# A change to a kernel

A Trainium2 kernel in raw Bass for eight cores. Each change is traced through the code before it is run; then its result is given, and at the end why.

## The inputs

From the reference program:

~~~python
D_MODEL = 1024
BATCH = 1
SEQ = 512
DEPTH = 1
MEM_LEN = 256
EPS = 1e-6
ROPE_THETA = 10000.0
HG_HEADS = 4
HG_DK = 128
HG_DV = 128
HG_WIDTH = HG_HEADS * HG_DK
HG_CHUNK = 64
DSA_HEADS = 8
DSA_Q_LORA = 256
DSA_KV_LORA = 128
DSA_NOPE = 64
DSA_ROPE = 32
DSA_VDIM = 64
DSA_WIDTH = DSA_HEADS * DSA_VDIM
IDX_HEADS = 8
IDX_DIM = 64
TOPK_MAX = 256
Q_BLOCK = 128
MEM_HEADS = 4
MEM_DH = 128
MEM_WIDTH = MEM_HEADS * MEM_DH
D_FF = 4 * D_MODEL
N_BRANCH = 3
IN_SPLITS = (HG_WIDTH, HG_WIDTH, HG_WIDTH, HG_WIDTH,
             DSA_Q_LORA, DSA_KV_LORA, DSA_ROPE, IDX_DIM, IDX_HEADS,
             MEM_WIDTH,
             N_BRANCH * D_MODEL)
IN_WIDTH = sum(IN_SPLITS)
kernel_name = 'hybrid_hgrn2_dsa_memxattn_block'
_drawn_inputs = setup_inputs
def setup_inputs(seed: int = 0) -> dict:
    key = jax.random.key(seed)
    ks = jax.random.split(key, 32)
    f32 = jnp.float32
    def nrm(k, shape, fan_in):
        return jax.random.normal(k, shape, f32) * fan_in ** -0.5
    def gain(k, shape):
        return 1.0 + 0.05 * jax.random.normal(k, shape, f32)
    L = DEPTH
    return {
        'x': jax.random.normal(ks[0], (BATCH, SEQ, D_MODEL), f32),
        'mem': jax.random.normal(ks[1], (BATCH, MEM_LEN, D_MODEL), f32),
        'attn_norm_w': gain(ks[2], (L, D_MODEL)),
        'w_in': nrm(ks[3], (L, D_MODEL, IN_WIDTH), D_MODEL),
        'hgrn_lower_bounds': 0.5 * jax.random.normal(ks[4], (L + 1, HG_WIDTH), f32),
        'hgrn_out_norm_w': gain(ks[5], (L, HG_WIDTH)),
        'dsa_q_norm_w': gain(ks[6], (L, DSA_Q_LORA)),
        'dsa_kv_norm_w': gain(ks[7], (L, DSA_KV_LORA)),
        'dsa_kidx_norm_w': gain(ks[8], (L, IDX_DIM)),
        'dsa_w_uq': nrm(ks[9], (L, DSA_Q_LORA, DSA_HEADS, DSA_NOPE), DSA_Q_LORA),
        'dsa_w_qr': nrm(ks[10], (L, DSA_Q_LORA, DSA_HEADS, DSA_ROPE), DSA_Q_LORA),
        'dsa_w_uk': nrm(ks[11], (L, DSA_HEADS, DSA_NOPE, DSA_KV_LORA), DSA_NOPE),
        'dsa_w_uv': nrm(ks[12], (L, DSA_HEADS, DSA_KV_LORA, DSA_VDIM), DSA_KV_LORA),
        'dsa_w_qidx': nrm(ks[13], (L, DSA_Q_LORA, IDX_HEADS, IDX_DIM), DSA_Q_LORA),
        'mem_norm_w': gain(ks[14], (L, D_MODEL)),
        'w_mem_kv': nrm(ks[15], (L, D_MODEL, 2 * MEM_WIDTH), D_MODEL),
        'w_br_hgrn': nrm(ks[16], (L, HG_WIDTH, D_MODEL), HG_WIDTH),
        'w_br_dsa': nrm(ks[17], (L, DSA_WIDTH, D_MODEL), DSA_WIDTH),
        'w_br_mem': nrm(ks[18], (L, MEM_WIDTH, D_MODEL), MEM_WIDTH),
        'w_out': nrm(ks[19], (L, D_MODEL, D_MODEL), D_MODEL),
        'mlp_norm_w': gain(ks[20], (L, D_MODEL)),
        'w_mlp_up': nrm(ks[21], (L, D_MODEL, D_FF), D_MODEL),
        'w_mlp_down': nrm(ks[22], (L, D_FF, D_MODEL), D_FF),
        'final_norm_w': gain(ks[23], (D_MODEL,)),
    }
def setup_inputs(seed=0):
    import zlib
    import numpy as np
    out = dict(_drawn_inputs(seed))
    spreads = {}
    factors = {'hgrn_out_norm_w': 15.557,
     'dsa_q_norm_w': 3.111,
     'dsa_kv_norm_w': 5.195,
     'dsa_kidx_norm_w': 3.577,
     'mem_norm_w': 8.0,
     'mlp_norm_w': 3.957}
    for name, (base, spread) in spreads.items():
        noise = np.random.default_rng([zlib.crc32(name.encode()), seed]).standard_normal(out[name].shape)
        drawn = base * np.exp(spread * noise) if base else spread * noise
        out[name] = __import__('jax').numpy.asarray(drawn.astype(out[name].dtype))
    for name, factor in factors.items():
        out[name] = (out[name] * factor).astype(out[name].dtype)
    return out
~~~

## The kernel

This version passes the check below. Parts that the changes do not touch are left out, as marked.

~~~python
from contextlib import ExitStack
import numpy as np
from concourse import mybir
CORES = 8
P = 128
D = 1024
T = 512
M = 256
Q = T // CORES
KT, TT, MT = D // P, T // P, M // P
EPS = 1e-6
H = 4
HP = H // 2
LEVELS = [32, 16, 8, 4, 2, 1]
NL = len(LEVELS)
DH = 8
JH = DH // 2
NOPE, ROPE, VD, LAT, QL, IDX = 64, 32, 64, 128, 256, 64
QK = IDX + ROPE
TOPK = 128
ROUNDS = TOPK // 8
SM = QL + DH + LAT + QK
# ... lines 23 to 27 left out
NEG = -1.0e30
TAKEN = -3.0e38
GROUPS = 4
N = 512
V_ATTN, V_MEM, V_MLP, V_LB = 0, KT, 2 * KT, 3 * KT
N_COLS = 3 * KT + 2 * H
R_Q, R_KV, R_KI, R_HG = 0, QL, QL + LAT, QL + LAT + IDX
# ... lines 35 to 44 stand in the diff
             ("PT", 0), ("mO",), ("PT", 1), ("pv", 0), ("PT", 2), ("pv", 1),
# ... lines 46 to 49 left out
UNITS_OF = {"sm": 1, "hf": 1, "proj": 2, "km": 1, "vm": 1, "mq": 2, "hqg": 4, "hv": 1, "gate": 4, "br": 2,
            "out": 4, "up": 4, "down": 4}
WIDTH_OF = {"sm": KT // 2 * SM, "proj": N_PROJ}
SPLIT = ("sm", "hf", "km", "vm", "hv")
SPREAD_OVER_TWO = {"sm": TT, "vm": MT, "hv": TT}
# ... lines 55 to 60 left out
SLOTS = 8
# ... lines 62 to 75 stand in the diff
        return [("qir",), ("qn",)]
# ... lines 77 to 81 left out
    for step in PE_ORDER:
        for key in banks_of(step):
# ... lines 84 to 90 left out
def last_bank(step):
    if step[0] == "pv":
        return ("pv",) if step[1] == JH - 1 else None
    if step[0] == "down":
        return ("down",) if step[1] == GROUPS - 1 else None
    if step[0] in SPREAD_OVER_TWO:
        return (step[0], SPREAD_OVER_TWO[step[0]] - 1) if step[1] == 1 else None
    return banks_of(step)[-1]
def unit_table():
    units, first, counted = [], {}, 0
    for step in PE_ORDER:
        first[step] = len(units)
        count = UNITS_OF.get(step[0], 0)
# ... lines 104 to 110 left out
def split_table(units):
    halves, counted = [], 0
    for n, (step, _, signal) in enumerate(units):
        if step[0] in ("hf", "km"):
            halves += [(n, 0, ("full", banks_of(step)[0])), (n, 1, signal)]
        elif step[0] in SPLIT:
# ... lines 117 to 123 stand in the diff
    UNITS, FIRST = unit_table()
    HALVES = split_table(UNITS)
    top = [-(-nc.sbuf_base // 32) * 32]
    def region(size):
        at = top[0]
        top[0] += -(-size // 32) * 32
        return at
    def place(name, shape, at=None, dt=f32):
        size = int(np.prod(shape[1:])) * 4
        return nc.alloc_sbuf_tensor_at(name, shape, dt, offset=region(size) if at is None else at)
    RING_AT = [region(UNIT * 4) for _ in range(SLOTS)]
    HI_AT = region(UNIT * 4)
# ... lines 136 to 144 left out
    col = place("col", [P, N_COLS])
    stat = place("stat", [P, 192])
    XH_AT, XL_AT = region(16384), region(16384)
    x_hi = place("x_hi", [P, KT, T], XH_AT, r32)
# ... lines 149 to 155 stand in the diff
    prob = place("prob", [P, JH, T], XS_AT)
# ... lines 157 to 163 stand in the diff
    mn_hi = place("mn_hi", [P, KT, M], MH_AT, r32)
    mn_lo = place("mn_lo", [P, KT, M], ML_AT, r32)
    lev = place("lev", [P, NL, H * Q], KV_AT)
    kmT = place("kmT", [P, H, M], KV_AT)
    vm = place("vm", [P, MT, H * P], KV_AT + 4096)
    lat = place("lat", [P, TT, NLAT])
    ckvT = place("ckvT", [P, T])
    kirT = place("kirT", [QK, T])
    cqT = place("cqT", [P, 2, Q])
    qiT = place("qiT", [QK, JH * P])
    qrT = place("qrT", [QK, JH * P])
    qnT = place("qnT", [P, JH * NOPE])
# ... lines 176 to 186 left out
    qr = place("qr", [P, JH, QK], QX_AT + 4096)
# ... lines 188 to 194 stand in the diff
    olatT = place("olatT", [P, JH * P], RELU_AT)
    final_row = place("final_row", [P, N], RELU_AT + 2048)
    WORK_AT, BIAS_AT = region(2048), region(2048)
    work = place("work", [P, T], WORK_AT)
    x_rb = place("x_rb", [P, T], BIAS_AT)
    bias = place("bias", [P, T], BIAS_AT)
    obT = place("obT", [P, JH, Q], BIAS_AT)
    HG_AT = region(13312)
# ... lines 203 to 209 left out
    mP = place("mP", [P, HP, M], HG_AT + 3072)
# ... lines 211 to 213 left out
    S = place("S", [P, H * P], HG_AT + 9216)
# ... lines 215 to 219 left out
    u = place("u", [P, 2, N], HG_AT + 6144)
# ... lines 221 to 227 stand in the diff
    gated = place("gated", [P, N], GATE_AT + 8192)
# ... lines 229 to 250 stand in the diff
        turn_of.append(uses[s])
    ident, fold = cst[:, 0:P], cst[:, P:2 * P]
    st = [0]
    def stats(n):
        st[0] += n
        return stat[:, st[0] - n:st[0]]
# ... lines 257 to 263 stand in the diff
    lbx = stats(6 * H)
    c0, c1, c2, c3 = stats(H), stats(H), stats(H), stats(H)
    w_raw, w_idx = stats(DH), stats(JH)
    m_max, m_nb, m_sum, m_inv = stats(HP), stats(HP), stats(HP), stats(HP)
# ... lines 268 to 272 left out
        at = (h % HP) * P + (h // HP) * Q
# ... lines 274 to 277 left out
    with ctx:
        bank = [ctx.enter_context(nc.psum_tensor(f"bank{n}", [P, N], f32)) for n in range(BANKS)]
        def sem(name):
            return ctx.enter_context(nc.semaphore(name))
        bank_full = [sem(f"bank_full{n}") for n in range(BANKS)]
        bank_taken = [sem(f"bank_taken{n}") for n in range(BANKS)]
        slot_in = [sem(f"slot_in{s}") for s in range(len(slots))]
        unit_used, split_done, second_hi, second_split, half_used = (
# ... lines 286 to 299 stand in the diff
        f_ready, log_f_ready, summed, decayed, kd_ready = (
            sem("f_ready"), sem("log_f_ready"), sem("summed"), sem("decayed"), sem("kd_ready"))
        lev_diff, lev_exp, lev_ready, A_ready, qd_ready = (
            sem("lev_diff"), sem("lev_exp"), sem("lev_ready"), sem("A_ready"), sem("qd_ready"))
# ... lines 304 to 310 left out
        def full(e, key):
            n, fills, _, _ = TURN[key]
            e.wait_ge(bank_full[n], fills)
        def taken(e, key):
            n, _, _, after = TURN[key]
            e.wait_ge(bank_taken[n], after)
        def used(e, signal):
# ... lines 318 to 323 stand in the diff
            at, side, _ = HALVES[n]
            width = WIDTH_OF.get(UNITS[at][0][0], UNIT) // 2
            cs = slice(side * width, (side + 1) * width)
            return slots[slot_of[at]][:, cs], w_hi[n % 2][:, 0:width], w_lo[slot_of[at]][:, cs]
        def bank_of(key):
            return bank[TURN[key][0]]
        def take(instruction, key):
            instruction.then_inc(bank_taken[TURN[key][0]], 1)
        block = ctx.enter_context(nc.Block())
        @block.sync
        def _(sp):
            def load(n):
                s = slot_of[n]
                if before[n]:
# ... lines 338 to 355 stand in the diff
                    sp.dma_start(rk[:], rope_k.rearrange("p (t c) -> p t c", t=TT)).then_inc(const_in, 16)
                    sp.dma_start(rq[:], rope_q).then_inc(const_in, 16)
# ... lines 358 to 368 stand in the diff
                load(n)
            sp.wait_ge(res_ready, 1)
            sp.dma_start(out, res[:]).then_inc(stored, 16)
            sp.wait_ge(stored, 16)
        @block.gpsimd
        def _(pool):
            count = [0]
            def link(instruction):
                count[0] += 1
                instruction.then_inc(pool_step, 1)
                pool.wait_ge(pool_step, count[0])
# ... lines 380 to 394 stand in the diff
                    pool.tensor_tensor(lo, whole, hi.bitcast(f32), ALU.subtract).then_inc(split_done, 1)
                halves_split[0] += count
            def gates_of_forgetting(h):
                pool.wait_ge(forget_made, h + 1)
                pool.tensor_scalar(b[:, h, :], k[:, h, :], c1[:, h:h + 1], c0[:, h:h + 1], ALU.mult,
                                   ALU.add).then_inc(f_ready, 1)
                pool.wait_ge(f_ready, h + 1)
                link(pool.tensor_scalar(ko[:, own(h)], k[:, h, 0:Q], c3[:, h:h + 1], c2[:, h:h + 1], ALU.mult, ALU.add))
# ... lines 403 to 419 stand in the diff
            gates_of_forgetting(3)
# ... lines 421 to 427 left out
        def _(pe):
            def free(key):
                n, _, before_, _ = TURN[key]
                if before_:
                    pe.wait_ge(bank_taken[n], before_)
            def filled(instruction, key):
                instruction.then_inc(bank_full[TURN[key][0]], 1)
# ... lines 435 to 438 left out
            def tell(instruction, signal):
# ... lines 440 to 442 left out
                else:
                    instruction.then_inc(unit_used if kind == "used" else half_used, 1)
            def done_with(instruction, step, n):
                tell(instruction, UNITS[FIRST[step] + n][2])
# ... lines 447 to 456 stand in the diff
                pe.matmul(out_ap, l_hi, r_lo, start=False, stop=False)
# ... lines 458 to 493 left out
            def transposes(key, sources):
                free(key)
                for n, src in enumerate(sources):
                    rows_, width = src.shape[0], src.shape[1]
                    last = pe.transpose(bank_of(key)[0:width, n * rows_:(n + 1) * rows_], src, ident[0:rows_, 0:rows_])
                filled(last, key)
# ... lines 500 to 510 left out
            def sparse_out():
# ... lines 512 to 514 left out
                for h in range(DH):
                    c = (h % JH) * P + (h // JH) * Q
# ... lines 517 to 543 stand in the diff
                                c = SM_FROM if name == "sm" and t else 0
# ... lines 545 to 547 left out
                                if kx == KT - 1 and t < len(keys) - 1:
# ... lines 549 to 564 stand in the diff
                        free(key)
                        h_part, l_part, signal = split_weights(step, n)
# ... lines 567 to 754 left out
        def _(act):
            count = [0]
            def link(instruction):
                count[0] += 1
                instruction.then_inc(act_step, 1)
                act.wait_ge(act_step, count[0])
            def copy(dst, key, src=None, scale=1.0):
                full(act, key)
                take(act.activation(dst, bank_of(key)[:] if src is None else src, ACT.Copy, scale=scale), key)
            def root(dst, ms, done):
# ... lines 765 to 785 stand in the diff
                full(act, ("sm", t))
# ... lines 787 to 793 left out
            for t in range(TT):
                taken(act, ("sm", t))
                link(act.activation(junk_act[:, 0:LAT], lat[:, t, 0:LAT], ACT.Square, scale=LAT ** -0.5,
                                    accum_out=s_ms[:, 1 + t:2 + t]))
                link(act.activation(junk_act[:, 0:IDX], lat[:, t, LAT:LAT + IDX], ACT.Square, scale=IDX ** -0.5,
# ... lines 799 to 807 stand in the diff
                taken(act, ("hf", h))
                act.activation(k[:, h, :], k[:, h, :], ACT.Tanh, scale=0.5).then_inc(forget_made, 1)
# ... lines 810 to 819 left out
            gate_tanh(2)
# ... lines 821 to 826 stand in the diff
                full(act, ("sc", j))
# ... lines 828 to 843 left out
            copy(qT[:], ("qT",), bank_of(("qT",))[:, 0:H * Q])
# ... lines 845 to 852 stand in the diff
            gate_tanh(1)
# ... lines 854 to 866 left out
            copy(mqT[:], ("mqT",), bank_of(("mqT",))[:, 0:HP * P])
# ... lines 868 to 877 stand in the diff
                act.activation(prob[:, j, :], prob[:, j, :], ACT.Exp, bias=d_max[:, j:j + 1],
                               accum_out=d_sum[:, j:j + 1]).then_inc(d_exped, 1)
# ... lines 880 to 913 left out
        def _(dve):
            count = [0]
            def link(instruction):
                count[0] += 1
                instruction.then_inc(dve_step, 1)
                dve.wait_ge(dve_step, count[0])
            def refine(rs, ms):
                sq = newton[:, 0:rs.shape[-1]]
                link(dve.reciprocal(rs, rs))
                link(dve.tensor_tensor(sq, rs, rs, ALU.mult))
# ... lines 924 to 962 stand in the diff
            dve.wait_ge(s_root, 1)
            link(refine(s_rs, s_ms))
            dve.wait_ge(const_in, 80)
# ... lines 966 to 983 left out
            link(rotate(kir[:, :, 0:IDX], lat[:, :, LAT:LAT + IDX], rk[:, :, 0:IDX], rk[:, :, IDX:2 * IDX],
# ... lines 985 to 994 stand in the diff
# ... lines 995 to 1002 left out
                take(dve.tensor_tensor(k[:, h, :], bank_of(("hf", h))[:], x_rb[:], ALU.mult), ("hf", h))
# ... lines 1004 to 1050 left out
            for n, m in enumerate(LEVELS):
                pairs = bo[:].rearrange("p (n m) -> p n m", m=2 * m)
# ... lines 1053 to 1068 stand in the diff
            dve.wait_ge(lev_exp, 1)
# ... lines 1070 to 1088 left out
            def merge(br, first=False):
# ... lines 1090 to 1093 left out
                taken(dve, ("br", br))
# ... lines 1095 to 1105 stand in the diff
                     ("lg", j))
                taken(dve, ("lg", j))
                dve.tensor_reduce(d_max[:, j:j + 1], prob[:, j, :], axis=AX.X, op=ALU.max, negate=True).then_inc(d_maxed, 1)
# ... lines 1109 to 1119 left out
                last = dve.tensor_scalar(oc[:, j * P:(j + 1) * P], bank_of(("mO",))[:, j * P:(j + 1) * P], m_inv[:, j:j + 1],
                                         None, ALU.mult)
# ... lines 1122 to 1126 left out
            for n, side in enumerate(SIDES):
# ... lines 1128 to 1132 left out
                dve.tensor_tensor(merged[:, cs], merged[:, cs], gated[:, cs], ALU.add).then_inc(merged_ready, 1)
# ... lines 1134 to 1139 stand in the diff
                full(dve, key)
# ... lines 1141 to 1159 left out
    const = np.concatenate([s == t, s % Q == t % Q], axis=1).astype(np.float32)
    s, t = s[:Q], t[:, :Q]
    levmask = np.concatenate([(s // (2 * m) == t // (2 * m)) & (s % (2 * m) < m) & (t % (2 * m) >= m) for m in LEVELS]
                             + [s == t], axis=1).astype(np.float32)
    own = core * Q + np.arange(Q)
    place = np.concatenate([own, own[0] - (T - Q) + np.arange(T - Q)])
    seen = (place[None, :] >= 0) & (place[None, :] <= own[:, None])
    mask = np.where(np.concatenate([seen, seen]), 0.0, NEG).astype(np.float32)
# ... lines 1168 to 1174 left out
        return np.concatenate(out, axis=1).astype(np.float32)
    rope_k = table(np.maximum(place, 0)).reshape(TT, P, 2 * QK).transpose(1, 0, 2).reshape(P, TT * 2 * QK)
# ... lines 1177 to 1179 left out
    hq, hf, hv, hg, sm = (n * H * P for n in range(5))
# ... lines 1181 to 1195 left out
    proj = np.concatenate([np.concatenate([per_head[:, JH * s:JH * (s + 1)].reshape(QL, -1),
                                           a["dsa_w_uq"][0][:, JH * s:JH * (s + 1)].reshape(QL, -1)], axis=1)
                           for s in range(2)], axis=1)
    hqg = np.concatenate([w_in[:, c + s * hh:c + (s + 1) * hh] for s in range(2) for c in (hq, hg)], axis=1)
    br = {0: "w_br_hgrn", 1: "w_br_dsa", 2: "w_br_mem"}
    up, down = a["w_mlp_up"][0], a["w_mlp_down"][0]
    made = {}
    for step in PE_ORDER:
# ... lines 1204 to 1231 left out
    stream = np.zeros((len(units), P, UNIT), np.float32)
# ... lines 1233 to 1235 left out
def lay_out(inputs):
    a = {n: np.asarray(v) for n, v in inputs.items()}
    ukz = np.zeros((P, DH, LAT), np.float32)
    for h in range(DH):
        ukz[NOPE * (h % 2):NOPE * (h % 2 + 1), h] = a["dsa_w_uk"][0][h]
    cols = np.concatenate([a["attn_norm_w"].reshape(KT, P), a["mem_norm_w"].reshape(KT, P),
                           a["mlp_norm_w"].reshape(2, KT // 2, P).transpose(1, 0, 2).reshape(KT, P),
                           a["hgrn_lower_bounds"].reshape(2 * H, P)]).T
    def both(row):
# ... lines 1245 to 1251 stand in the diff
    maps = []
    for core in range(CORES):
        const, levmask, mask, rope_k, rope_q = shape_constants(core)
        own = tokens[core * Q:(core + 1) * Q]
# ... lines 1256 to 1265 stand in the diff
    from concourse.bass_utils import run_bass_kernel_spmd
    nc = bacc.Bacc("TRN2", target_bir_lowering=False, num_devices=CORES)
    maps = [{f"in_{n}": np.ascontiguousarray(m[n]) for n in ARGS} for m in lay_out(inputs)]
# ... lines 1269 to 1275 left out
~~~

## The check

Each version is built for the chip and then run in the instruction-level simulator with its race detector on. The run must end, and the outputs must be finite and agree with the reference within bounds. A version can fail by a data race, a semaphore race, a deadlock, NaN or inf, wrong values, a read of memory that it has not written, or a refusal by the build. The simulator fills memory that was never written with NaN and refuses most reads of bytes that still belong to an earlier tile.

## Change 1, to the kernel above

~~~diff
--- before.py
+++ after.py
@@ -35,10 +35,10 @@
 N_ROWS = R_HG + HP * P
 N_PROJ = 2 * JH * (QK + NOPE)
 UNIT = 2048
-PE_ORDER = ([("xT",), ("sm", 0), ("sm", 1), ("rs",), ("hf", 0), ("cqT",), ("ckvT",), ("proj",), ("kirT",),
-             ("gate", 2), ("hf", 1), ("qiT",), ("qrT",), ("qnT",)] +
+PE_ORDER = ([("sm", 0), ("sm", 1), ("rs",), ("hf", 0), ("cqT",), ("ckvT",), ("proj",), ("kirT",), ("mms",),
+             ("gate", 2), ("hf", 1), ("mrs",), ("qiT",), ("qrT",), ("qnT",)] +
             [("sc", j) for j in range(JH)] + [("hqg",), ("hv", 0), ("gate", 0), ("hv", 1), ("qT",)] +
-            [("kdT", t) for t in range(TT)] + [("memT", n) for n in range(4)] + [("gate", 1), ("S",)] +
+            [("kdT", t) for t in range(TT)] + [("gate", 1), ("S",)] +
             [("lev", h) for h in range(H)] +
             [("km", 0), ("o",), ("mq",), ("km", 1), ("oaT",), ("mqT",), ("qa", 0), ("qa", 1),
              ("vm", 0), ("br", 0), ("vm", 1), ("mL",), ("lg", 0), ("lg", 1), ("mP",), ("lg", 2), ("lg", 3),
@@ -62,14 +62,14 @@
 BANKS = 8
 def banks_of(step):
     name, at = step[0], step[1:]
+    if step == ("sm", 1):
+        return [("ms",)]
     if name in SPREAD_OVER_TWO:
         return [(name, t) for t in range(SPREAD_OVER_TWO[name])] if at[0] == 0 else []
     if step in WITHIN:
         return WITHIN[step]
     if step in BY_HALVES:
         return [step + (side,) for side in SIDES]
-    if name == "xT":
-        return [(name, kk) for kk in range(KT)]
     if name in ("hf", "km"):
         return [(name, 2 * at[0]), (name, 2 * at[0] + 1)]
     if name == "proj":
@@ -117,7 +117,7 @@
             counted += 1
             halves += [(n, 0, ("half", counted)), (n, 1, signal)]
     return halves
-def hybrid_block(nc, x, mem, stream, ukz, wuv, const, rope_k, rope_q, levmask, mask, cols, rows, final_rows, out):
+def hybrid_block(nc, x, xown, mem, stream, ukz, wuv, const, rope_k, rope_q, levmask, mask, cols, rows, final_rows, out):
     f32, r32 = mybir.dt.float32, mybir.dt.float32r
     ALU, ACT, AX = mybir.AluOpType, mybir.ActivationFunctionType, mybir.AxisListType
     TURN = bank_turns()
@@ -149,7 +149,8 @@
     x_lo = place("x_lo", [P, KT, T], XL_AT, r32)
     xq = place("xq", [P, KT, Q])
     XS_AT = region(16384)
-    xs = place("xs", [P, TT, D], XS_AT)
+    xr = place("xr", [P, KT, T], XS_AT)
+    msq = place("msq", [P, KT, M], XS_AT)
     b = place("b", [P, H, T], XS_AT)
     k = place("k", [P, H, T], XS_AT + 8192)
     kdT = place("kdT", [P, TT, H * P], XS_AT + 8192)
@@ -157,7 +158,11 @@
     uT = place("uT", [P, GROUPS, N], XS_AT)
     probT = place("probT", [P, JH, T], XS_AT + 8192)
     MEM_AT = region(8192)
-    memn = place("memn", [P, MT, D], MEM_AT)
+    sq = place("sq", [P, 4, T], MEM_AT)
+    memr = place("memr", [P, KT, M], MEM_AT)
+    MSUM_AT = region(M * 4)
+    msum = place("msum", [P, M], MSUM_AT)
+    m_rb = place("m_rb", [P, M], MSUM_AT)
     V_AT = region(8192)
     v = place("v", [P, TT, H * P], V_AT)
     MH_AT, ML_AT, KV_AT, FREE_AT = XH_AT, XH_AT + 8192, XL_AT, XL_AT + 8192
@@ -188,7 +193,9 @@
     qn = place("qn", [P, JH * NOPE], QX_AT + 5632)
     uk = place("uk", [P, DH * LAT], QX_AT)
     uv = place("uv", [P, DH * VD], QX_AT + 4096)
-    xo = place("xo", [P, N])
+    XO_AT = region(N * 4)
+    xo = place("xo", [P, N], XO_AT)
+    xsum = place("xsum", [P, T], XO_AT)
     RELU_AT = region(4096)
     relu = place("relu", [P, 2, T], RELU_AT)
     Am = place("Am", [Q, 2, (NL + 1) * Q], RELU_AT)
@@ -221,7 +228,6 @@
     res = place("res", [P, N], HG_AT + 10240)
     GATE_AT = region(6 * N * 4)
     junk_act = place("junk_act", [P, D], GATE_AT)
-    junk_dve = place("junk_dve", [P, D], GATE_AT + 4096)
     gate = {br: place(f"gate{br}", [P, N], GATE_AT + n * N * 4) for n, br in enumerate((2, 0, 1))}
     levk = place("levk", [P, NL, H * Q], GATE_AT + 6144)
     merged = place("merged", [P, N], GATE_AT + 6144)
@@ -229,22 +235,25 @@
     mgT = place("mgT", [P, N], GATE_AT + 10240)
     if top[0] > nc.sbuf_top:
         raise ValueError(f"{top[0] - nc.sbuf_top} bytes too many")
-    extra = [(("hv", TT - 1), FREE_AT), (("vm", MT - 1), MH_AT), (("vm", MT - 1), ML_AT), (("vm", MT - 1), HI_AT),
-             (("mO",), KV_AT), (("memT", 3), MEM_AT), (("o",), V_AT), (("pv",), XS_AT + 8192)]
-    early = [(None, V_AT, ("hv", 0)), (None, HG_AT, ("sc", 0)), (("qn",), GATE_AT + N * 4, ("gate", 0))]
-    places = ([(None, at, None) for at in RING_AT] + [(key, at, None) for key, at in extra] + early)
-    slots = [place(f"slot{n}", [P, UNIT], at) for n, (_, at, _) in enumerate(places)]
-    w_lo = [place(f"w_lo{n}", [P, UNIT], at, r32) for n, (_, at, _) in enumerate(places)]
-    holder = [("full", key) if key else None for key, _, _ in places]
-    free_from = [max(i for i, step in enumerate(PE_ORDER) if last_bank(step) == key) if key else 0 for key, _, _ in places]
-    until = [PE_ORDER.index(step) if step else len(PE_ORDER) for _, _, step in places]
+    extra = [(("full", ("hv", TT - 1)), FREE_AT, ("hv", 1)), (("full", ("vm", MT - 1)), MH_AT, ("vm", 1)),
+             (("full", ("vm", MT - 1)), ML_AT, ("vm", 1)), (("full", ("vm", MT - 1)), HI_AT, ("vm", 1)),
+             (("full", ("mO",)), KV_AT, ("mO",)), (("mem", KT), MEM_AT, ("gate", 1)), (("full", ("o",)), V_AT, ("o",)),
+             (("full", ("pv",)), XS_AT + 8192, ("pv", JH - 1))]
+    early = [(None, V_AT, None, ("hv", 0)), (None, HG_AT, None, ("sc", 0)),
+             (("full", ("qn",)), GATE_AT + N * 4, ("proj",), ("gate", 0))]
+    places = [(None, at, None, None) for at in RING_AT] + [spot + (None,) for spot in extra] + early
+    slots = [place(f"slot{n}", [P, UNIT], spot[1]) for n, spot in enumerate(places)]
+    w_lo = [place(f"w_lo{n}", [P, UNIT], spot[1], r32) for n, spot in enumerate(places)]
+    holder = [spot[0] for spot in places]
+    free_from = [PE_ORDER.index(spot[2]) if spot[2] else 0 for spot in places]
+    until = [PE_ORDER.index(spot[3]) if spot[3] else len(PE_ORDER) for spot in places]
     slot_of, before = [], []
     for n, (step, _, signal) in enumerate(UNITS):
         now = PE_ORDER.index(step)
         s = min((s for s in range(len(slots)) if now < until[s]), key=lambda s: (free_from[s], until[s]))
         slot_of.append(s)
         before.append(holder[s])
-        holder[s], free_from[s] = signal, now + n / len(UNITS) / 2
+        holder[s], free_from[s] = signal, now + (n + 1) / len(UNITS) / 2
     uses, turn_of = {}, []
     for s in slot_of:
         uses[s] = uses.get(s, 0) + 1
@@ -257,7 +266,7 @@
     eps, eps_4, one, tick = stats(1), stats(1), stats(1), stats(1)
     x_ms, x_rs, x_rq, x_rh = stats(TT), stats(TT), stats(1), stats(1)
     b_last = stats(H)
-    m_ms, m_rs = stats(MT), stats(MT)
+    m_ms, m_rs, m_half = stats(MT), stats(MT), stats(MT)
     s_ms, s_rs = stats(9), stats(9)
     o_ms, o_rs = stats(HP), stats(HP)
     newton = stats(12)
@@ -286,14 +295,15 @@
             sem("unit_used"), sem("split_done"), sem("second_hi"), sem("second_split"), sem("half_used"))
         x_hi_made, xq_made, mn_hi_made, own_scales_made, forget_made = (
             sem("x_hi_made"), sem("xq_made"), sem("mn_hi_made"), sem("own_scales_made"), sem("forget_made"))
-        x_in = [[sem(f"x_in{side}_{t}") for t in range(TT)] for side in range(2)]
-        mem_in, ident_in, first_half_in, first_in, const_in, uk_in, uv_in, final_in = (
-            sem("mem_in"), sem("ident_in"), sem("first_half_in"), sem("first_in"),
-            sem("const_in"), sem("uk_in"), sem("uv_in"), sem("final_in"))
+        x_in = [sem(f"x_in{c}") for c in range(KT // 2)]
+        first_half_in = [sem("first_half_in0"), sem("first_half_in1")]
+        mem_in, ident_in, first_in, const_in, uk_in, uv_in, xo_in, final_in = (
+            sem("mem_in"), sem("ident_in"), sem("first_in"),
+            sem("const_in"), sem("uk_in"), sem("uv_in"), sem("xo_in"), sem("final_in"))
         dve_step, act_step, pool_step = sem("dve_step"), sem("act_step"), sem("pool_step")
-        eps_set, x_even_squared, x_odd_squared, x_root, x_rstd = (
-            sem("eps_set"), sem("x_even_squared"), sem("x_odd_squared"), sem("x_root"), sem("x_rstd"))
-        m_squared, m_root, m_rstd, m_scaled = sem("m_squared"), sem("m_root"), sem("m_rstd"), sem("m_scaled")
+        eps_set, x_lo_made, x_squared, x_summed, x_root, x_rstd = (
+            sem("eps_set"), sem("x_lo_made"), sem("x_squared"), sem("x_summed"), sem("x_root"), sem("x_rstd"))
+        m_squared, m_summed, m_rstd, mn_lo_made = sem("m_squared"), sem("m_summed"), sem("m_rstd"), sem("mn_lo_made")
         sqrt_loaded, lb_diff, lb_exp, lb_ready = sem("sqrt_loaded"), sem("lb_diff"), sem("lb_exp"), sem("lb_ready")
         s_root, lat_normed, keys_roped, cq_normed = sem("s_root"), sem("lat_normed"), sem("keys_roped"), sem("cq_normed")
         q_roped, relu_used = sem("q_roped"), sem("relu_used")
@@ -318,6 +328,8 @@
             kind, what = signal
             if kind == "full":
                 full(e, what)
+            elif kind == "mem":
+                e.wait_ge(mn_lo_made, what)
             else:
                 e.wait_ge(unit_used if kind == "used" else half_used, what)
         def half_parts(n):
@@ -338,18 +350,16 @@
                     used(sp, before[n])
                 step, _, _ = UNITS[n]
                 width = WIDTH_OF.get(step[0], UNIT)
-                at = width // 2 if n == 0 else 0
-                sp.dma_start(slots[s][:, at:width], stream[n][:, at:width]).then_inc(slot_in[s], 16)
+                sp.dma_start(slots[s][:, 0:width], stream[n][:, 0:width]).then_inc(slot_in[s], 16)
+            sp.dma_start(col[:], cols).then_inc(first_in, 16)
+            for c in range(KT // 2):
+                sp.dma_start(xr[:, 2 * c:2 * c + 2, :], x[c].rearrange("p (k t) -> p k t", k=2)).then_inc(x_in[c], 16)
+                n, width = c // 2, WIDTH_OF["sm"] // 2
+                cs = slice(c % 2 * width, (c % 2 + 1) * width)
+                sp.dma_start(slots[slot_of[n]][:, cs], stream[n][:, cs]).then_inc(
+                    slot_in[slot_of[n]] if c % 2 else first_half_in[n], 16)
             sp.dma_start(cst[:], const).then_inc(ident_in, 16)
-            sp.dma_start(col[:], cols).then_inc(first_in, 16)
-            for side in range(2):
-                cs = slice(side * N, (side + 1) * N)
-                for t in range(TT):
-                    sp.dma_start(xs[:, t, cs], x[t * P:(t + 1) * P, cs]).then_inc(x_in[side][t], 16)
-                if side == 0:
-                    sp.dma_start(slots[slot_of[0]][:, 0:WIDTH_OF["sm"] // 2],
-                                 stream[0][:, 0:WIDTH_OF["sm"] // 2]).then_inc(first_half_in, 16)
-            for n in range(len(UNITS)):
+            for n in range(2, len(UNITS)):
                 step, at, _ = UNITS[n]
                 if at == 0 and step == ("hf", 0):
                     sp.dma_start(row[:], rows).then_inc(const_in, 16)
@@ -358,11 +368,14 @@
                     sp.dma_start(causal[:], mask).then_inc(const_in, 16)
                     sp.dma_start(lmask[:], levmask).then_inc(const_in, 16)
                 if at == 0 and step == ("proj",):
-                    sp.dma_start(memn[:], mem.rearrange("(n p) d -> p n d", p=P)).then_inc(mem_in, 16)
+                    sp.wait_ge(x_summed, KT - 1)
+                    sp.dma_start(memr[:], mem.rearrange("p (k m) -> p k m", k=KT)).then_inc(mem_in, 16)
                 if at == 0 and step == ("km", 0):
                     full(sp, ("qnT",))
                     sp.dma_start(uk[:], ukz).then_inc(uk_in, 16)
                     sp.dma_start(uv[:], wuv).then_inc(uv_in, 16)
+                    full(sp, ("ms",))
+                    sp.dma_start(xo[:], xown).then_inc(xo_in, 16)
                 if at == 0 and step == ("up", 2):
                     full(sp, ("o",))
                     sp.dma_start(final_row[:], final_rows).then_inc(final_in, 16)
@@ -380,15 +393,12 @@
             halves_split = [0]
             def split(count):
                 for n in range(halves_split[0], halves_split[0] + count):
-                    if n == 1:
+                    if n in (0, 2):
                         continue
                     at = HALVES[n][0]
                     slot = slot_of[at]
                     whole, hi, lo = half_parts(n)
-                    if n == 0:
-                        pool.wait_ge(first_half_in, 16)
-                    else:
-                        pool.wait_ge(slot_in[slot], 16 * turn_of[at])
+                    pool.wait_ge(slot_in[slot], 16 * turn_of[at])
                     if n >= 2:
                         used(pool, HALVES[n - 2][2])
                     link(pool.tensor_scalar(hi, whole, 1.0, 1.0, ALU.mult, ALU.mult))
@@ -403,17 +413,19 @@
                 link(pool.tensor_scalar(k[:, h, Q:T], k[:, h, Q:T], c3[:, h:h + 1], c2[:, h:h + 1], ALU.mult, ALU.add))
             link(pool.memset(qi[:, :, IDX:QK], 0.0))
             link(pool.memset(qr[:, :, 0:IDX], 0.0))
+            link(pool.memset(m_half, -0.5))
             split(2)
             split(4)
-            for kk in range(KT):
-                taken(pool, ("xT", kk))
+            pool.wait_ge(x_lo_made, KT)
             pool.tensor_tensor(xq[:], x_hi[:, :, 0:Q].bitcast(f32), x_lo[:, :, 0:Q].bitcast(f32), ALU.add).then_inc(xq_made, 1)
-            pool.wait_ge(m_rstd, 1)
-            for mt in range(MT):
-                pool.tensor_scalar(memn[:, mt, :], memn[:, mt, :], m_rs[:, mt:mt + 1], 1.0, ALU.mult,
-                                   ALU.mult).then_inc(m_scaled, 1)
+            pool.wait_ge(m_squared, 1)
+            link(pool.tensor_tensor(msq[:, 0:4, :], msq[:, 0:4, :], msq[:, 4:8, :], ALU.add))
+            link(pool.tensor_tensor(msq[:, 0:2, :], msq[:, 0:2, :], msq[:, 2:4, :], ALU.add))
+            pool.tensor_tensor(msum[:], msq[:, 0, :], msq[:, 1, :], ALU.add).then_inc(m_summed, 1)
+            split(2)
+            taken(pool, ("mms",))
+            pool.tensor_tensor(m_rs, m_ms, m_half, ALU.pow).then_inc(m_rstd, 1)
             pool.wait_ge(lb_ready, 1)
-            split(2)
             gates_of_forgetting(0)
             gates_of_forgetting(1)
             gates_of_forgetting(2)
@@ -447,10 +459,10 @@
             def split_weights(step, side):
                 at = FIRST[step]
                 n = [half_[:2] for half_ in HALVES].index((at, side))
-                if n == 1:
-                    pe.wait_ge(second_split, 1)
+                if n in (0, 2):
+                    pe.wait_ge(second_split, n // 2 + 1)
                 else:
-                    pe.wait_ge(split_done, n if n else 1)
+                    pe.wait_ge(split_done, max(n - 1, 1))
                 return half_parts(n)[1:] + (HALVES[n][2],)
             def three(out_ap, l_hi, l_lo, r_hi, r_lo, first, last):
                 pe.matmul(out_ap, l_hi, r_hi, start=first, stop=False)
@@ -517,27 +529,26 @@
                     last = pe.matmul(bank_of(("ob",))[VD * (h % 2):VD * (h % 2 + 1), (h // 2) * Q:(h // 2 + 1) * Q],
                                      uv[:, h * VD:(h + 1) * VD], olatT[:, c:c + Q], start=True, stop=True)
                 filled(last, ("ob",))
+            def sums_of_squares(key, summed_, count, squares, n):
+                pe.wait_ge(summed_, count)
+                free(key)
+                for t in range(n):
+                    last = pe.matmul(bank_of(key)[:, t:t + 1], squares[:, t * P:(t + 1) * P], one, start=True, stop=True)
+                filled(last, key)
             for step in PE_ORDER:
                 name, at = step[0], step[1:]
-                if name == "xT":
-                    pe.wait_ge(ident_in, 16)
-                    for side, t, i in ((side, t, i) for side in range(2) for t in range(TT) for i in range(KT // 2)):
-                        kk = side * KT // 2 + i
-                        if i == 0:
-                            pe.wait_ge(x_in[side][t], 16)
-                        last = pe.transpose(bank_of(("xT", kk))[:, t * P:(t + 1) * P], xs[:, t, kk * P:(kk + 1) * P], ident)
-                        if t == TT - 1:
-                            filled(last, ("xT", kk))
-                elif name in SPREAD_OVER_TWO:
+                if name in SPREAD_OVER_TWO:
                     keys = [(name, t) for t in range(SPREAD_OVER_TWO[name])]
                     hi, lo = (mn_hi, mn_lo) if name == "vm" else (x_hi, x_lo)
                     width, per = (SM if name == "sm" else N), KT // 4
                     for side in range(2):
+                        if step == ("sm", 1) and side == 1:
+                            sums_of_squares(("ms",), x_summed, KT - 1, xsum, TT)
                         h_part, l_part, signal = split_weights(step, side)
                         for kk in range(per):
                             kx = (at[0] * 2 + side) * per + kk
                             if name == "sm":
-                                taken(pe, ("xT", kx))
+                                pe.wait_ge(x_lo_made, kx + 1)
                             for t, key in enumerate(keys):
                                 if kx == 0:
                                     free(key)
@@ -549,16 +560,17 @@
                                     filled(last, key)
                         tell(last, signal)
                 elif name == "rs":
+                    pe.wait_ge(ident_in, 16)
                     pe.wait_ge(x_rstd, 1)
                     transposes(step, [x_rs[:, t:t + 1].to_broadcast([P, P]) for t in range(TT)])
-                elif name == "memT":
-                    pe.wait_ge(m_scaled, MT)
-                    transposes(step, [memn[:, mt, kk * P:(kk + 1) * P] for kk in (2 * at[0], 2 * at[0] + 1)
-                                      for mt in range(MT)])
+                elif name == "mms":
+                    sums_of_squares(step, m_summed, 1, msum, MT)
+                elif name == "mrs":
+                    pe.wait_ge(m_rstd, 1)
+                    transposes(step, [m_rs[:, mt:mt + 1].to_broadcast([P, P]) for mt in range(MT)])
                 elif name in ("hf", "km"):
                     if name == "km" and at[0] == 0:
-                        for n in range(4):
-                            taken(pe, ("memT", n))
+                        pe.wait_ge(mn_lo_made, KT)
                     hi, lo, width = (x_hi, x_lo, T) if name == "hf" else (mn_hi, mn_lo, M)
                     for n in range(2):
                         key = (name, 2 * at[0] + n)
@@ -765,21 +777,23 @@
                 act.activation(dst, ms, ACT.Sqrt, bias=eps).then_inc(done, 1)
             act.wait_ge(eps_set, 1)
             act.activation(tick, eps, ACT.Sqrt).then_inc(sqrt_loaded, 1)
-            def square(dst, src, done):
-                act.activation(junk_act[:], src, ACT.Square, scale=D ** -0.5, accum_out=dst).then_inc(done, 1)
             act.wait_ge(first_in, 16)
-            for kk in range(KT):
-                if kk == KT // 2:
-                    act.wait_ge(slot_in[slot_of[0]], 16)
-                    whole, hi, _ = half_parts(1)
+            for c in range(KT // 2):
+                act.wait_ge(x_in[c], 16)
+                for kk in (2 * c, 2 * c + 1):
+                    act.activation(x_hi[:, kk, :], xr[:, kk, :], ACT.Copy,
+                                   scale=col[:, V_ATTN + kk:V_ATTN + kk + 1]).then_inc(x_hi_made, 1)
+                if c % 2 == 0:
+                    act.wait_ge(first_half_in[c // 2], 16)
+                    if c:
+                        used(act, HALVES[0][2])
+                    whole, hi, _ = half_parts(c)
                     act.activation(hi, whole, ACT.Copy).then_inc(second_hi, 1)
-                full(act, ("xT", kk))
-                act.activation(x_hi[:, kk, :], bank_of(("xT", kk))[:], ACT.Copy,
-                               scale=col[:, V_ATTN + kk:V_ATTN + kk + 1]).then_inc(x_hi_made, 1)
-            for n, t in enumerate((0, 2)):
-                square(x_ms[:, t:t + 1], xs[:, t, :], x_even_squared)
-                act.wait_ge(x_even_squared, n + 1)
-            act.wait_ge(x_odd_squared, 2)
+                for kk in (2 * c, 2 * c + 1):
+                    if kk >= 4:
+                        act.wait_ge(x_summed, max(kk - 4, 1))
+                    act.activation(sq[:, kk % 4, :], xr[:, kk, :], ACT.Square).then_inc(x_squared, 1)
+            taken(act, ("ms",))
             root(x_rs, x_ms, x_root)
             act.wait_ge(x_rstd, 1)
             for t in range(TT):
@@ -799,9 +813,8 @@
                                     accum_out=s_ms[:, 1 + TT + t:2 + TT + t]))
             root(s_rs, s_ms, s_root)
             act.wait_ge(mem_in, 16)
-            square(m_ms[:, 0:1], memn[:, 0, :], m_squared)
-            act.wait_ge(m_squared, 2)
-            root(m_rs, m_ms, m_root)
+            act.wait_ge(x_lo_made, KT)
+            act.activation(msq[:], memr[:], ACT.Square).then_inc(m_squared, 1)
             act.wait_ge(lb_diff, 1)
             act.activation(lbx[:, 3 * H:5 * H], lbx[:, H:3 * H], ACT.Exp).then_inc(lb_exp, 1)
             def forget_tanh(h):
@@ -821,6 +834,7 @@
             copy(qiT[:], ("qiT",), bank_of(("qiT",))[0:QK, :])
             copy(qrT[:], ("qrT",), bank_of(("qrT",))[0:QK, :])
             copy(qnT[:], ("qnT",), bank_of(("qnT",))[:, 0:2 * P])
+            copy(m_rb[:], ("mrs",), bank_of(("mrs",))[:, 0:M])
             forget_tanh(2)
             forget_tanh(3)
             for j in range(JH):
@@ -845,8 +859,7 @@
             for t in range(TT):
                 copy(kdT[:, t, :], ("kdT", t))
             for kk in range(KT):
-                full(act, ("memT", kk // 2))
-                act.activation(mn_hi[:, kk, :], bank_of(("memT", kk // 2))[:, kk % 2 * M:(kk % 2 + 1) * M], ACT.Copy,
+                act.activation(mn_hi[:, kk, :], memr[:, kk, :], ACT.Copy,
                                scale=col[:, V_MEM + kk:V_MEM + kk + 1]).then_inc(mn_hi_made, 1)
             act.wait_ge(lev_diff, 1)
             act.activation(lev[:], lev[:], ACT.Exp).then_inc(lev_exp, 1)
@@ -868,10 +881,10 @@
             copy(qaT[:, :, 0:Q], ("qa", 0), bank_of(("qa", 0))[:].rearrange("p (j t) -> p j t", j=JH)[:, :, 0:Q])
             copy(qaT[:, :, Q:P], ("qa", 1), bank_of(("qa", 1))[:].rearrange("p (j t) -> p j t", j=JH)[:, :, Q:P])
             for mt in range(MT):
-                copy(vm[:, mt, :], ("vm", mt))
+                copy(vm[:, mt, :], ("vm", mt), scale=m_rs[:, mt:mt + 1])
             act.wait_ge(m_maxed, 1)
             for j in range(HP):
-                act.activation(mP[:, j, :], bank_of(("mL",))[:, j * M:(j + 1) * M], ACT.Exp, bias=m_nb[:, j:j + 1],
+                act.activation(mP[:, j, :], mP[:, j, :], ACT.Exp, bias=m_nb[:, j:j + 1],
                                scale=MEM_SCALE, accum_out=m_sum[:, j:j + 1]).then_inc(m_exped, 1)
             for j in range(JH):
                 act.wait_ge(d_maxed, j + 1)
@@ -924,39 +937,39 @@
                 link(dve.scalar_tensor_tensor(sq, ms, EPS, sq, ALU.add, ALU.mult))
                 link(dve.tensor_scalar(sq, sq, -0.5, 1.5, ALU.mult, ALU.add))
                 return dve.tensor_tensor(rs, rs, sq, ALU.mult)
-            def square(dst, src, junk, done):
-                dve.tensor_tensor_reduce(out=junk, in0=src, in1=src, scale=1.0 / D, scalar=0.0, op0=ALU.mult,
-                                         op1=ALU.add, accum_out=dst).then_inc(done, 1)
             link(dve.memset(one, 1.0))
             link(dve.memset(s_ms, 1.0))
             link(dve.memset(eps_4, 4.0 * EPS))
             dve.memset(eps, EPS).then_inc(eps_set, 1)
-            for kk in range(KT):
-                if kk == KT // 2:
-                    dve.wait_ge(second_hi, 1)
-                    whole, hi, lo = half_parts(1)
+            dve.wait_ge(first_in, 16)
+            for c in range(KT // 2):
+                for kk in (2 * c, 2 * c + 1):
+                    dve.wait_ge(x_hi_made, kk + 1)
+                    dve.scalar_tensor_tensor(x_lo[:, kk, :], xr[:, kk, :], col[:, V_ATTN + kk:V_ATTN + kk + 1],
+                                             x_hi[:, kk, :].bitcast(f32), ALU.mult, ALU.subtract).then_inc(x_lo_made, 1)
+                if c % 2 == 0:
+                    dve.wait_ge(second_hi, c // 2 + 1)
+                    whole, hi, lo = half_parts(c)
                     dve.tensor_tensor(lo, whole, hi.bitcast(f32), ALU.subtract).then_inc(second_split, 1)
-                dve.wait_ge(x_hi_made, kk + 1)
-                take(dve.scalar_tensor_tensor(x_lo[:, kk, :], bank_of(("xT", kk))[:], col[:, V_ATTN + kk:V_ATTN + kk + 1],
-                                              x_hi[:, kk, :].bitcast(f32), ALU.mult, ALU.subtract), ("xT", kk))
-            for n, t in enumerate((1, 3)):
-                square(x_ms[:, t:t + 1], xs[:, t, :], junk_dve[:], x_odd_squared)
-                dve.wait_ge(x_odd_squared, n + 1)
+                for kk in (2 * c, 2 * c + 1):
+                    dve.wait_ge(x_squared, kk + 1)
+                    if kk > 1:
+                        dve.wait_ge(x_summed, kk - 1)
+                    if kk:
+                        dve.tensor_tensor(xsum[:], sq[:, 0, :] if kk == 1 else xsum[:], sq[:, kk % 4, :],
+                                          ALU.add).then_inc(x_summed, 1)
+            full(dve, ("ms",))
+            take(dve.tensor_scalar(x_ms, bank_of(("ms",))[:, 0:TT], 1.0 / D, None, ALU.mult), ("ms",))
             dve.wait_ge(x_root, 1)
             refine(x_rs, x_ms).then_inc(x_rstd, 1)
             dve.wait_ge(x_rstd, 1)
             link(dve.tensor_copy(x_rq[0:Q, :], x_rs[0:Q, 0:1]))
             link(dve.tensor_copy(x_rq[Q:P, :], x_rs[0:Q, 0:1]))
             dve.tensor_scalar(x_rh, x_rq, 0.5, None, ALU.mult).then_inc(own_scales_made, 1)
-            for side in range(2):
-                link(dve.tensor_copy(xo[side * Q:(side + 1) * Q, :], xs[0:Q, 0, side * N:(side + 1) * N]))
-            dve.wait_ge(first_in, 16)
             a0, a1 = col[:, V_LB:V_LB + H], col[:, V_LB + H:V_LB + 2 * H]
             link(dve.tensor_tensor(lbx[:, 0:H], a0, a1, ALU.max))
             link(dve.tensor_tensor(lbx[:, H:2 * H], a0, lbx[:, 0:H], ALU.subtract))
             dve.tensor_tensor(lbx[:, 2 * H:3 * H], a1, lbx[:, 0:H], ALU.subtract).then_inc(lb_diff, 1)
-            dve.wait_ge(mem_in, 16)
-            square(m_ms[:, 1:2], memn[:, 1, :], junk_dve[:], m_squared)
             taken(dve, ("sm", 0))
             link(dve.tensor_scalar(w_idx[0:Q, :], w_raw[0:Q, 0:JH], DH ** -0.5, None, ALU.mult))
             link(dve.tensor_scalar(w_idx[Q:P, :], w_raw[0:Q, JH:DH], DH ** -0.5, None, ALU.mult))
@@ -985,10 +998,10 @@
                         parts(tmp1, TT, IDX), parts(tmp2, TT, IDX)))
             rotate(kir[:, :, IDX:QK], lat[:, :, LAT + IDX:NLAT], rk[:, :, 2 * IDX:2 * IDX + ROPE],
                    rk[:, :, 2 * IDX + ROPE:2 * QK], parts(tmp1, TT, ROPE), parts(tmp2, TT, ROPE)).then_inc(keys_roped, 1)
-            dve.wait_ge(m_root, 1)
-            refine(m_rs, m_ms).then_inc(m_rstd, 1)
             full(dve, ("kirT",))
             take(dve.tensor_copy(kirT[:], bank_of(("kirT",))[0:QK, :]), ("kirT",))
+            full(dve, ("mms",))
+            take(dve.tensor_scalar(m_ms, bank_of(("mms",))[:, 0:MT], 1.0 / D, EPS, ALU.mult, ALU.add), ("mms",))
             dve.wait_ge(lb_exp, 1)
             e0, e1, total = lbx[:, 3 * H:4 * H], lbx[:, 4 * H:5 * H], lbx[:, 5 * H:6 * H]
             link(dve.tensor_tensor(total, e0, e1, ALU.add))
@@ -1053,16 +1066,10 @@
                 ref = pairs[:, :, m - 1:m].to_broadcast([P, H * Q // (2 * m), 2 * m])
                 link(dve.tensor_tensor(lev[:, n, :].rearrange("p (n m) -> p n m", m=2 * m), pairs, ref, ALU.subtract))
             dve.scalar_tensor_tensor(lev[:], lev[:], -1.0, lev[:], ALU.mult, ALU.min).then_inc(lev_diff, 1)
-            for n in range(4):
-                dve.wait_ge(mn_hi_made, 2 * n + 2)
-                for i in range(2):
-                    kk = 2 * n + i
-                    last = dve.scalar_tensor_tensor(mn_lo[:, kk, :], bank_of(("memT", n))[:, i * M:(i + 1) * M],
-                                                    col[:, V_MEM + kk:V_MEM + kk + 1], mn_hi[:, kk, :].bitcast(f32),
-                                                    ALU.mult, ALU.subtract)
-                    if i == 0:
-                        link(last)
-                take(last, ("memT", n))
+            for kk in range(KT):
+                dve.wait_ge(mn_hi_made, kk + 1)
+                dve.scalar_tensor_tensor(mn_lo[:, kk, :], memr[:, kk, :], col[:, V_MEM + kk:V_MEM + kk + 1],
+                                         mn_hi[:, kk, :].bitcast(f32), ALU.mult, ALU.subtract).then_inc(mn_lo_made, 1)
             taken(dve, ("qT",))
             dve.wait_ge(decayed, 1)
             dve.tensor_tensor(qd[:], qT[:], eb[:], ALU.mult).then_inc(qd_ready, 1)
@@ -1095,11 +1102,13 @@
                 return None if first else dve.tensor_tensor(merged[:], merged[:], gated[:], ALU.add)
             merge(0, True)
             full(dve, ("mL",))
-            link(dve.tensor_reduce(m_max, bank_of(("mL",))[:].rearrange("p (j m) -> p j m", j=HP), axis=AX.X, op=ALU.max))
+            take(dve.tensor_tensor(mP[:], bank_of(("mL",))[:].rearrange("p (j m) -> p j m", j=HP),
+                                   m_rb[:].unsqueeze(1).to_broadcast([P, HP, M]), ALU.mult), ("mL",))
+            taken(dve, ("mL",))
+            link(dve.tensor_reduce(m_max, mP[:], axis=AX.X, op=ALU.max))
             dve.tensor_scalar(m_nb, m_max, -MEM_SCALE, None, ALU.mult).then_inc(m_maxed, 1)
             dve.wait_ge(m_exped, HP)
             link(dve.reciprocal(m_inv, m_sum))
-            take(dve.memset(newton[:, 0:1], 0.0), ("mL",))
             def sparse_max(j):
                 full(dve, ("lg", j))
                 take(dve.scalar_tensor_tensor(prob[:, j, :], bank_of(("lg", j))[:], DSA_SCALE, bias[:], ALU.mult, ALU.add),
@@ -1134,6 +1143,7 @@
             for n, side in enumerate(SIDES):
                 key, cs = ("out", side), slice(n * N // 2, (n + 1) * N // 2)
                 full(dve, key)
+                dve.wait_ge(xo_in, 16)
                 take(dve.tensor_tensor(h1[:, cs], xo[:, cs], bank_of(key)[:, 0:N // 2], ALU.add), key)
                 key = ("hT", side)
                 weight = col[:, V_MLP + n * HP * 2:V_MLP + (n + 1) * HP * 2].unsqueeze(2).to_broadcast([P, 2 * HP, Q])
@@ -1245,7 +1255,7 @@
         return np.repeat(row.reshape(2, -1), Q, axis=0)
     rows = np.concatenate([np.repeat(np.concatenate([a["dsa_q_norm_w"], a["dsa_kv_norm_w"], a["dsa_kidx_norm_w"]], axis=1),
                                      P, axis=0), both(a["hgrn_out_norm_w"])], axis=1)
-    shared = {"mem": a["mem"][0], "stream": weight_units(a), "ukz": ukz.reshape(P, DH * LAT),
+    shared = {"mem": a["mem"][0].T.reshape(KT, P, M).transpose(1, 0, 2).reshape(P, KT * M), "stream": weight_units(a), "ukz": ukz.reshape(P, DH * LAT),
               "wuv": a["dsa_w_uv"][0].transpose(1, 0, 2).reshape(LAT, DH * VD), "cols": cols, "rows": rows,
               "final_rows": both(a["final_norm_w"])}
     tokens = a["x"][0]
@@ -1256,10 +1266,12 @@
         x = np.zeros((T, D), np.float32)
         x[0:Q] = own
         x[T - core * Q:T] = tokens[0:core * Q]
-        maps.append(shared | {"x": x, "const": const,
+        turned = x.T.reshape(KT // 2, 2, P, T).transpose(0, 2, 1, 3).reshape(KT // 2, P, 2 * T)
+        packed = np.concatenate([own[:, 0:N], own[:, N:D]], axis=0)
+        maps.append(shared | {"x": turned, "xown": packed, "const": const,
                               "rope_k": rope_k, "rope_q": rope_q, "levmask": levmask, "mask": mask})
     return maps
-ARGS = ["x", "mem", "stream", "ukz", "wuv", "const", "rope_k", "rope_q", "levmask", "mask", "cols", "rows",
+ARGS = ["x", "xown", "mem", "stream", "ukz", "wuv", "const", "rope_k", "rope_q", "levmask", "mask", "cols", "rows",
         "final_rows"]
 def kernel(**inputs):
     import concourse.bacc as bacc
~~~

### Trace

1. Hunks in diff order.
- `PE_ORDER` loses `xT` and `memT`, gains `mms`, `mrs`. `banks_of` gives `("sm", 1)` the bank `("ms",)`.
- The signature gains `xown`. `xr` (16384 B) and `msq` (8192 B) share XS_AT. `sq` and `memr` share MEM_AT. `msum` and `m_rb` share a new 1024 B region. `xsum` shares `xo`'s bytes. `junk_dve` goes.
- Slot places carry explicit free steps and a `("mem", KT)` holder.
- `m_half` and new semaphores appear.
- SP loads x already turned, in four chunks, interleaved with the four `sm` halves.
- Pool skips halves 0 and 2, makes `m_summed` and `m_rstd`. PE gets `sums_of_squares`.
- ACT makes `x_hi`, halves 0 and 2, squares, `msq`, `m_rb`, and scales `vm`.
- DVE makes `x_lo`, `xsum`, `x_ms`, `m_ms`, `mn_lo`, scaled `mP`.
- Host layout of x, mem and xown.

2. Host layout. `x.T.reshape(4, 2, P, T).transpose(0, 2, 1, 3)` puts x[t, (2c+k)·128+p] at [c, p, k, t], and the DMA lands it in `xr[p, 2c+k, t]`. The mem layout gives `memr[p, kk, m]` likewise. `packed` stacks columns 0:512 of the 64 own rows over columns 512:1024, exactly the layout the removed `tensor_copy` pair built. `ARGS` and the signature agree in order.

3. Halves. Unit 0 gives halves 0 and 1, unit 1 gives 2 and 3, hf0 gives 4 and 5. At c=0 the DMA signals `first_half_in[0]`, at c=1 the unit's `slot_in`; c=2 and 3 repeat this for unit 1. Half width is 4·488/2 = 976 columns, so the two DMAs are disjoint. Pool's `split(2)` does only n=1 (`split_done` 1). `split(4)` does 3, 4, 5 (`split_done` 2, 3, 4). PE waits `max(n - 1, 1)`: 1, 2, 3, 4 for n=1, 3, 4, 5. Halves 0 and 2 wait `second_split` 1 and 2. Counts agree.

4. Is `w_hi[0]` overwritten early by half 2? ACT at c=2 calls `used(act, HALVES[0][2])`, i.e. `half_used >= 1`, raised after sm0 side 0. That side needs `x_lo_made` 2 and `second_split` 1, both made at c=0, so it neither races nor locks. Pool's n=4 waits for half 2, `half_used >= 2`.

5. The `sq` ring, by hand. DVE: kk=0 only waits; kk=1 adds sq0 and sq1, `x_summed`=1; kk=2 waits 1 and makes 2; kk=7 waits 6 and makes 7. ACT: kk=4 and 5 wait 1 (sq0 and sq1 read at 1); kk=6 waits 2 (sq2 read); kk=7 waits 3 (sq3 read). The accumulating read of `xsum` always follows its own semaphore, which a DVE read-after-write needs by the Trainium skill's "VectorE: DVE Perf Modes".

6. `sums_of_squares(("ms",), x_summed, 7, ...)` inside sm1. Could PE block what it waits for? ACT c=3 and DVE c=3 need no later PE result; the only PE dependency is `half_used` 1. The output [128, 1] per t has 128 stationary columns from `xsum` and `one` as moving operand. `one` is written by DVE before `x_summed`. Each `start=True` clears bits, not data ("PSUM — Partial Sum Buffer"), so four single-shot columns survive. DVE takes the bank once, ACT waits for that, then the root. Scale 1/D is applied. The other sm accumulations have their own keys; `bank_turns` is left out.

7. XS_AT. ACT writes `msq` over `xr[0:4]` after `x_lo_made` 8. `k[:, h]` over `xr[4:8]` is written by DVE, which waited `x_squared` 8. Pool's `b` overlaps `msq`: the last msq read raises `m_summed`, PE's mms waits for it, and Pool waits `taken(mms)` before `b`. Ordered.

8. MEM_AT. The mem DMA waits `x_summed` 7, after the last `sq` read. The following weight slot waits `mn_lo_made` 8, and every mn_lo waited for its mn_hi. Both `memr` readers are covered.

9. Msum and `m_rb`. ACT writes `m_rb` after `full(mrs)`; mrs waited `m_rstd`, which follows `taken(mms)`. So PE's reads of `msum` are complete. `xo` is loaded after `full(sp, ("ms",))`, so `xsum` is finished; DVE waits `xo_in` 16 before h1.

10. A cycle around mms? Pool waits `m_squared`, which ACT gives after `mem_in` and `s_root`; neither needs mms. Then Pool sums and splits halves 6 and 7 (hf1), needing hf0's banks full, earlier in PE order. DVE takes mms after kirT, before waiting `lb_exp`; ACT's exp follows `msq`. `lb_ready` follows. PE's mrs gets `m_rstd` after that split. Nothing closes a loop.

11. Slots: n=0 takes HG_AT (lowest `until`), n=1 V_AT, n=2 to 9 the eight rings, hqg then V_AT, ring 0, the gate spot (free_from 6, holder `full(qn)`), ring 1. V_AT's last weights are read before `hv` in PE order. `(n + 1)` keeps unit 0's slot from looking free at 0.

12. Mathematics of mem. Keys and values are now unnormalised. `mrs` holds m_rs[m] along the columns, so DVE's product with the `mL` bank normalises keys; `vm` rows are tokens, scaled by `m_rs[:, mt]`. EPS enters in `m_ms`, and power −0.5 gives the reciprocal root. ACT sees `m_rs` through `full(mrs)`.

13. `mP` is now written by DVE ahead of ACT. The one PSUM operand is legal, and `taken(dve, ("mL",))` precedes the reduce. ACT waits `m_maxed`. Some neighbours of HG_AT+3072 stand in left-out lines; the write follows `full(mL)`, as the former ACT write did through `m_maxed`.

14. mn_hi over x_hi: ACT has waited for the kdT banks, after hv1 in PE order. mn_lo follows through `mn_hi_made`.

15. `pool.tensor_tensor(m_rs, m_ms, m_half, ALU.pow)`: all SBUF, and `m_half` was linked after its memset. The Trainium skill does not say whether Pool takes pow; it stays the open build risk. Stat grows by 2 columns; the printed ones total about 118 of 192. SBUF grows by 1024 B, and the total cannot be formed. The semaphore count falls by one.

16. Weighing: no printed line yields a race, a cycle or a wrong factor. The riskiest new access is `msq` over `xr`, closed by `act.wait_ge(x_lo_made, KT)`, and its reuse as `b`, closed by `taken(pool, ("mms",))`. What remains is Pool's pow, 1024 B of space and the unseen HG_AT neighbours. The forecast is a pass.

Verdict before the run: it passes the check (chance of passing: 77 in 100).

### Result

The version passed the check. It also gave the right result on a Trainium2 chip.

## Why change 1 passed

A near version failed with a data race:

~~~text
RaceCondition: Single-core race (core 0)
WRITE(slot17_155) without proper synchronization with prior op WRITE(slot17_155) that updates first_half_in0 to 16, but this WRITE only waited on first_half_in0 >= 0. Both are SDMA packets (numbered per (queue, engine) ring, over the whole run, in the order their producers registered them): prior is packets on HWDGE queue of SP (qSPDynamicHW) engines 0,1,2,3,4,5,6,7,8,9,10,11,12,13,14,15 (#2 on engine 0); current is packets on HWDGE queue of SP (qSPDynamicHW) engines 0,1,2,3,4,5,6,7,8,9,10,11,12,13,14,15 (#6 on engine 0): same ring (engine 0), but no packet from #2 up to (not including) #6 car [cut]
[cut]
~~~

From that version to this one:

~~~diff
--- before.py
+++ after.py
@@ -254,5 +254,5 @@
         slot_of.append(s)
         before.append(holder[s])
-        holder[s], free_from[s] = signal, now + n / len(UNITS) / 2
+        holder[s], free_from[s] = signal, now + (n + 1) / len(UNITS) / 2
     uses, turn_of = {}, []
     for s in slot_of:
~~~

The easiest place to break is the slot choice for the two `sm` units. SP now issues their halves directly, in a loop with no `used(sp, before[n])`, so nothing makes unit 1's load wait for unit 0. Safety rests on the units having different slots.

Slots are picked by the smallest `(free_from[s], until[s])`. Unit 0, at `now` 0, takes slot 17 (`HG_AT`), because its `until` is `("sc", 0)`. With `(n + 1) / len(UNITS) / 2`, its `free_from` rises above 0, so unit 1 takes slot 16 (`V_AT`), still at 0.

The near version adds `n / len(UNITS) / 2`, which is 0 for unit 0. Slot 17 stays the minimum and unit 1 takes it too. The message fits exactly: counting `cols` as #0, #2 is the first half of unit 0, signalling `first_half_in0`, and #6 is the first half of unit 1. Both write `slot17`, and #6 waited on `first_half_in0 >= 0`, which is no wait.

The deciding rule comes from the code and the message. The DMA page agrees: writes of two DMAs on one ring may finish out of order, and the completion semaphore is the ordering to use.

The trace in hindsight. The forecast was right. Step 11 decided it: it runs the allocator, gives unit 0 `HG_AT` and unit 1 `V_AT`, and names `(n + 1)` as what keeps unit 0's slot from looking free at 0. It does not connect this with the missing `used` call in SP's new loop. The recount agrees on 976 columns, 118 printed stat columns and one semaphore fewer. The result settles Pool's `ALU.pow` and the space doubt of step 15, and shows no race at the `mP` neighbours of step 13, which rested on left-out lines.

To carry over. When loads are moved out of a loop that waits for a slot's previous holder, run the slot allocator by hand for exactly those loads, including the tie at index 0, and check that no two of them get one slot.
